# A change to a kernel

A Trainium2 kernel in Tile. Each change is traced through the code before it is run; then its result is given, and at the end why.

## The inputs

From the reference program:

~~~python
D_MODEL = 1024
BATCH = 1
SEQ = 512
DEPTH = 1
N_META = 16
EPS = 1e-6
DA_HEADS = 4
DA_HEAD_DIM = 64
DA_V_DIM = 2 * DA_HEAD_DIM
DA_WIDTH = DA_HEADS * DA_V_DIM
ROPE_THETA = 500000.0
ROPE_DIM = DA_HEAD_DIM // 4
Q_BLOCK = 128
GLA_HEADS = 4
GLA_DK = 64
GLA_DV = 128
GLA_WIDTH = GLA_HEADS * GLA_DV
GLA_GATE_RANK = 16
GLA_TAU = 16.0
GLA_CHUNK = 64
MIX_WIDTH = DA_WIDTH + GLA_WIDTH
IN_SIZES = (DA_HEADS * 2 * DA_HEAD_DIM, DA_HEADS * 2 * DA_HEAD_DIM, DA_WIDTH, GLA_HEADS * GLA_DK, GLA_HEADS * GLA_DK, GLA_WIDTH, GLA_WIDTH, GLA_GATE_RANK, GLA_GATE_RANK)
IN_WIDTH = sum(IN_SIZES)
PEER_HEADS = 8
PEER_NKEYS = 128
PEER_EXPERTS = PEER_NKEYS * PEER_NKEYS
PEER_KEY_DIM = 128
PEER_TOPK = 16
PEER_BLOCK = 256
kernel_name = 'hymba_diffattn_gla_peer_encoder'
_drawn_inputs = setup_inputs
def setup_inputs(seed: int = 0) -> dict:
    key = jax.random.key(seed)
    ks = jax.random.split(key, 24)
    nrm = lambda k, shape, s: jax.random.normal(k, shape, jnp.float32) * s
    gain = lambda k, shape: 1.0 + 0.02 * jax.random.normal(k, shape, jnp.float32)
    return {
        'x': nrm(ks[0], (BATCH, SEQ, D_MODEL), 1.0),
        'meta_tokens': nrm(ks[1], (N_META, D_MODEL), 1.0),
        'ln1_w': gain(ks[2], (DEPTH, D_MODEL)),
        'w_in': nrm(ks[3], (DEPTH, D_MODEL, IN_WIDTH), D_MODEL ** -0.5),
        'da_lambda_q1': nrm(ks[4], (DEPTH, DA_HEAD_DIM), 0.1),
        'da_lambda_k1': nrm(ks[5], (DEPTH, DA_HEAD_DIM), 0.1),
        'da_lambda_q2': nrm(ks[6], (DEPTH, DA_HEAD_DIM), 0.1),
        'da_lambda_k2': nrm(ks[7], (DEPTH, DA_HEAD_DIM), 0.1),
        'da_subln_w': gain(ks[8], (DEPTH, DA_V_DIM)),
        'gla_gate_w2_f': nrm(ks[9], (DEPTH, GLA_GATE_RANK, GLA_HEADS * GLA_DK), GLA_GATE_RANK ** -0.5),
        'gla_gate_b_f': nrm(ks[10], (DEPTH, GLA_HEADS * GLA_DK), 0.1),
        'gla_gate_w2_b': nrm(ks[11], (DEPTH, GLA_GATE_RANK, GLA_HEADS * GLA_DK), GLA_GATE_RANK ** -0.5),
        'gla_gate_b_b': nrm(ks[12], (DEPTH, GLA_HEADS * GLA_DK), 0.1),
        'gla_norm_w': gain(ks[13], (DEPTH, GLA_DV)),
        'w_out': nrm(ks[14], (DEPTH, MIX_WIDTH, D_MODEL), MIX_WIDTH ** -0.5),
        'ln2_w': gain(ks[15], (DEPTH, D_MODEL)),
        'peer_w_q': nrm(ks[16], (DEPTH, D_MODEL, PEER_HEADS * 2 * PEER_KEY_DIM), D_MODEL ** -0.5),
        'peer_sub_keys': nrm(ks[17], (DEPTH, PEER_HEADS, 2, PEER_NKEYS, PEER_KEY_DIM), PEER_KEY_DIM ** -0.5),
        'peer_u': nrm(ks[18], (DEPTH, PEER_EXPERTS, D_MODEL), D_MODEL ** -0.5),
        'peer_v': nrm(ks[19], (DEPTH, PEER_EXPERTS, D_MODEL), PEER_HEADS ** -0.5),
        'final_norm_w': gain(ks[20], (D_MODEL,)),
    }
def setup_inputs(seed=0):
    import zlib
    import numpy as np
    out = dict(_drawn_inputs(seed))
    spreads = {}
    factors = {'da_subln_w': 31.382,
     'gla_gate_b_f': 2.972,
     'gla_gate_b_b': 3.164,
     'gla_norm_w': 44.652,
     'final_norm_w': 25.839,
     'ln2_w': 18.465}
    for name, (base, spread) in spreads.items():
        noise = np.random.default_rng([zlib.crc32(name.encode()), seed]).standard_normal(out[name].shape)
        drawn = base * np.exp(spread * noise) if base else spread * noise
        out[name] = jnp.asarray(drawn.astype(out[name].dtype))
    for name, factor in factors.items():
        out[name] = (out[name] * factor).astype(out[name].dtype)
    return out
~~~

## The kernel

This version passes the check below. Parts that the changes do not touch are left out, as marked.

~~~python
import math
from contextlib import ExitStack
import numpy as np
import concourse.bass as bass
import concourse.tile as tile
from concourse import mybir
F32 = mybir.dt.float32
F32R = mybir.dt.float32r
F16 = mybir.dt.float16
BF = mybir.dt.bfloat16
I32 = mybir.dt.int32
I16 = mybir.dt.int16
U32 = mybir.dt.uint32
AF = mybir.ActivationFunctionType
ALU = mybir.AluOpType
AX = mybir.AxisListType
SYNC = mybir.DependencyInfo(mybir.DependencyClass.Sync, mybir.DependencyReason.DATA)
PSUM = bass.MemoryType.PSUM
DRAM = bass.MemoryType.DRAM
P = 128
D = 1024
KD = D // P
T = 512
NT = T // P
NM = 16
TM = T + NM
EPS = 1e-6
H = 4
LAM0 = 0.2
PH = 8
NK = 128
TOPK = 16
NE = NK * NK
LEVELS = [64, 32, 16, 8, 4, 2, 1]
ND = T - P
GS = 2.0 ** 14
SB = 3
AHEAD = 2
LAG = 4
GP = 0
GA = 5
NSTG = 2
ET = 3
VR = 5
VG = 6
RA = 0.9
RV = 0.5
RUV = 2.8
LA = 72
NCAND = 80
G1 = 8
ATAG = "aagp"
BL = 32
OB = 8
def _emit(ctx, tc, I, out, dbg=None, stop=None):
    nc = tc.nc
    dbg = dbg or {}
    def dump(name, src):
        if name in dbg:
            nc.sync.dma_start(out=dbg[name], in_=src)
    cst = ctx.enter_context(tc.tile_pool(name="cst", bufs=1))
    stm = ctx.enter_context(tc.tile_pool(name="stm", bufs=3))
    big = ctx.enter_context(tc.tile_pool(name="big", bufs=1))
    drm = ctx.enter_context(tc.tile_pool(name="drm", bufs=1, space=DRAM))
    psum = {}
    def bank(shape=(P, 512), tag="a"):
        pool, bufs = psum[tag]
        return pool.tile(list(shape), F32, name="bank" + tag, tag="bank" + tag, bufs=bufs)
    def load_c(name, shape, dt=F32):
        t_ = cst.tile(list(shape), dt, name=name)
        nc.sync.dma_start(out=t_, in_=I[name])
        return t_
    def load_b(name, n):
        t_ = cst.tile([P, n], F32, name=name)
        nc.sync.dma_start(out=t_, in_=I[name].to_broadcast([P, n]))
        return t_
    def stream(src, bufs=SB, eng=None):
        raw = stm.tile([P, 1024], F32, name="raw", tag="raw", bufs=3)
        nc.sync.dma_start(out=raw, in_=src)
        hi = stm.tile([P, 1024], F32R, name="hi", tag="hi", bufs=bufs)
        nc.scalar.copy(hi, raw)
        lo = stm.tile([P, 1024], F32R, name="lo", tag="lo", bufs=bufs)
        (eng or nc.vector).tensor_sub(lo, raw, hi.bitcast(F32))
        return hi, lo
    plan, ready = [], []
    def nxt():
        while plan and len(ready) < AHEAD + 1:
            ready.append(stream(*plan.pop(0)))
        return ready.pop(0)
    def mm3(o, ah, al, bh, bl, start, stop):
        nc.tensor.matmul(o, lhsT=ah, rhs=bh, start=start, stop=False)
        nc.tensor.matmul(o, lhsT=ah, rhs=bl, start=False, stop=False)
        return nc.tensor.matmul(o, lhsT=al, rhs=bh, start=False, stop=stop)
    def split(hi, lo, src):
        nc.scalar.copy(hi, src)
        nc.vector.tensor_sub(lo, src, hi.bitcast(F32))
    def rstd(dst, ss, n):
        nc.scalar.activation(dst, ss, AF.Ln, scale=1.0 / n, bias=eps[:dst.shape[0]])
        nc.scalar.activation(dst, dst, AF.Exp, scale=-0.5)
        nc.vector.tensor_scalar(ss, ss, 1.0 / n, EPS, op0=ALU.mult, op1=ALU.add)
        nc.vector.tensor_mul(ss, ss, dst)
        nc.vector.tensor_mul(ss, ss, dst)
        nc.vector.tensor_scalar(ss, ss, -0.5, 1.5, op0=ALU.mult, op1=ALU.add)
        nc.vector.tensor_mul(dst, dst, ss)
    nc.scalar.preload_act_table_set("natural_log_exp_and_others")
    ident = load_c("ident", [P, P])
    eps = cst.tile([P, 1], F32, name="eps")
    nc.vector.memset(eps, EPS)
    hn0 = cst.tile([P, D], F32, name="hn0")
    acc0 = cst.tile([P, D], F32, name="acc0")
    idx = cst.tile([P, NK], I32, name="idx")
    sact = cst.tile([P, NK], F32, name="sact")
    gate0 = cst.tile([P, PH, TOPK], F32, name="gate0")
    ln2 = cst.tile([P, KD], F32, name="ln2")
    nc.sync.dma_start(out=ln2, in_=I["ln2"])
    io16 = cst.tile([P, TOPK], F32, name="io16")
    nc.sync.dma_start(out=io16, in_=I["iota"][:, :TOPK].to_broadcast([P, TOPK]))
    act_hi = big.tile([P, KD, TM], F32R, name="act_hi", tag="act_hi")
    act_lo = big.tile([P, KD, TM], F32R, name="act_lo", tag="act_lo")
    hT_d = drm.tile([P, KD, ND], F32, name="hT_d")
    W_d = drm.tile([P, ND // BL, NK, BL], F32, name="W_d")
    A_d = drm.tile([P, NK, ND], F32, name="A_d")
    front = ExitStack()
    psf = front.enter_context(tc.tile_pool(name="psf", bufs=1, space=PSUM))
    psum.update(a=(psf, 4), g=(psf, 2), p=(psf, 2))
    f1 = front.enter_context(tc.tile_pool(name="f1", bufs=1))
    f2 = front.enter_context(tc.tile_pool(name="f2", bufs=2))
    def te(name, shape, dt=F32):
        return f2.tile(list(shape), dt, name=name, tag="te", bufs=3)
    def tg(name, shape, dt=F32):
        return f2.tile(list(shape), dt, name=name, tag="tg", bufs=7)
    def tq(name, shape, dt=F32):
        return f2.tile(list(shape), dt, name=name, tag="tq", bufs=4)
    def fx(name, shape, tag, dt=F32):
        return f1.tile(list(shape), dt, name=name, tag=tag)
    def top16(a, ai, sc):
        nc.vector.max(a[:, 0:8], sc)
        nc.vector.max_index(ai[:, 0:8], a[:, 0:8], sc)
        nc.vector.match_replace(sc, a[:, 0:8], sc, -3.0e38)
        nc.vector.max(a[:, 8:16], sc)
        nc.vector.max_index(ai[:, 8:16], a[:, 8:16], sc)
    def topk2(tsv_, tiv_, sm, cand, tf, eq, zs):
        ts_ = tsv_.rearrange("p (h c) r -> p h c r", c=2)
        ti_ = tiv_.rearrange("p (h c) r -> p h c r", c=2)
        nc.vector.tensor_copy(tf, ti_)
        nc.vector.tensor_add(cand[:, :, 0:16], ts_[:, :, 1, :], ts_[:, :, 0, 0:1].to_broadcast([P, PH, 16]))
        nc.vector.tensor_add(cand[:, :, 16:72].rearrange("p h (a b) -> p h a b", b=8),
                             ts_[:, :, 1, None, 0:8].to_broadcast([P, PH, 7, 8]),
                             ts_[:, :, 0, 1:8, None].to_broadcast([P, PH, 7, 8]))
        nc.vector.tensor_add(cand[:, :, 72:80], ts_[:, :, 0, 8:16], ts_[:, :, 1, 0:1].to_broadcast([P, PH, 8]))
        bsv = sm("bsv")
        bp = sm("bp", U32)
        for h in range(PH):
            top16(bsv[:, h, :], bp[:, h, :], cand[:, h, :])
        gate = sm("gate")
        nc.vector.tensor_sub(gate, bsv, bsv[:, :, 0:1].to_broadcast([P, PH, TOPK]))
        nc.scalar.activation(gate, gate, AF.Exp)
# ... lines 158 to 176 left out
        for j, pos in enumerate((rf, cf)):
# ... lines 178 to 185 left out
            res.append(o)
        return gate, res[0], res[1]
    anchors = []
    GB = 32
    def gather(src, hk):
        r = gat[0]()
        g = nc.gpsimd.indirect_dma_start(out=r, out_offset=None, in_=src,
                                         in_offset=bass.IndirectOffsetOnAxis(ap=idx[:, hk:hk + 1], axis=0))
        if len(anchors) > 2:
            tc.add_manual_dep(g.ins, anchors[-3], SYNC, reason="pace")
        return r
    pend = []
    lag = [LAG]
    def use():
        half, hk, r = pend.pop(0)
        if half:
            nc.vector.scalar_tensor_tensor(acc0, r, sact[:, hk:hk + 1], acc0, op0=ALU.mult, op1=ALU.add)
            return
        nc.vector.tensor_tensor_reduce(r, r, hn0, scale=1.0, scalar=0.0, op0=ALU.mult, op1=ALU.add,
                                       accum_out=sact[:, hk:hk + 1])
        if hk % GB == GB - 1:
            w = slice(hk + 1 - GB, hk + 1)
            nc.scalar.activation(sact[:, w], sact[:, w], AF.Gelu)
            nc.vector.tensor_mul(sact[:, w], sact[:, w], gate0.rearrange("p h r -> p (h r)")[:, w])
    def flush():
        while pend:
            use()
    def sparse():
        for half in range(2):
            for hk in range(NK):
                if len(pend) > lag[0]:
                    use()
                pend.append((half, hk, gather(I["uv"[half]], hk)))
                yield
        flush()
# ... lines 221 to 225 left out
    for t in range(1, NT + 1):
        r = P if t < NT else NM
        nc.sync.dma_start(out=xt_[t][:r], in_=I["x"][t * P:(t + 1) * P, :] if t < NT else I["meta"])
    for t in range(NT + 1):
        r = P if t < NT else NM
        xt = xt_[t]
        ss = f2.tile([P, 1], F32, name="ss")
        xn = te("xn", [P, D])
        nc.scalar.activation(xn[:r], xt[:r], AF.Square, accum_out=ss[:r])
        rs = f2.tile([P, 1], F32, name="rs")
        rstd(rs[:r], ss[:r], D)
        nc.vector.scalar_tensor_tensor(xn[:r], xt[:r], rs[:r], ln1[:r], op0=ALU.mult, op1=ALU.mult)
        for hf in range(2):
            b = bank((P, 4, P))
            for k in range(4):
                kk = hf * 4 + k
# ... lines 242 to 248 left out
    rot = f1.tile([P, P], F32, name="rot")
# ... lines 250 to 255 left out
    def gemm_t(m, meta):
        hi, lo = nxt()
        hi = hi.rearrange("p (k m) -> p k m", m=P)
        lo = lo.rearrange("p (k m) -> p k m", m=P)
        b = bank(tag="g")
        bm = bank(tag="g") if meta else None
        for k in range(KD):
            mm3(b[:m], hi[:, k, :m], lo[:, k, :m], act_hi[:, k, :T], act_lo[:, k, :T], k == 0, k == KD - 1)
            if meta:
                mm3(bm[:m, :NM], hi[:, k, :m], lo[:, k, :m], act_hi[:, k, T:], act_lo[:, k, T:], k == 0, k == KD - 1)
        return b, bm
    def proj_rope(c, meta, name):
        n = TM if meta else T
        b, bm = gemm_t(P, meta)
        raw = tq("rraw", [P, TM])
        nc.scalar.copy(raw[:, :T], b)
        if meta:
            nc.scalar.copy(raw[:, T:], bm[:, :NM])
        br = bank(tag="p")
        nc.tensor.matmul(br, lhsT=rot, rhs=raw[:, :T], start=True, stop=True)
        if meta:
            brm = bank(tag="p")
            nc.tensor.matmul(brm[:, :NM], lhsT=rot, rhs=raw[:, T:], start=True, stop=True)
        dst = f1.tile([P, n], F32, name=name)
        nc.vector.tensor_mul(dst[:, :T], br, rops[:, :T])
        if meta:
            nc.vector.tensor_mul(dst[:, T:], brm[:, :NM], rops[:, T:])
        nc.gpsimd.tensor_mul(raw[:, :n], raw[:, :n], ropc[:, :n])
        nc.vector.tensor_add(dst, dst, raw[:, :n])
        return dst
    def proj_half(c0, n, evac):
        parts = [nxt() for c in range(2)]
        for t in range(n):
            r = P if t < NT else NM
            cols = slice(t * P, t * P + r)
            b = bank(tag="g")
            for k in range(KD):
                hi, lo = parts[k // 4]
                w = slice((k % 4) * 256, (k % 4) * 256 + 256)
                mm3(b[:r, :256], act_hi[:, k, cols], act_lo[:, k, cols], hi[:, w], lo[:, w], k == 0, k == KD - 1)
            evac(t, r, b[:r, :256])
    lam4 = fx("lam4", [P, 4, 64], "S0")
    nc.sync.dma_start(out=lam4.rearrange("p a b -> p (a b)"), in_=I["lam"].to_broadcast([P, 256]))
    lsum = f1.tile([P, 2], F32, name="lsum")
    ljunk = fx("ljunk", [P, 64], "S1")
    for j in range(2):
        nc.vector.tensor_tensor_reduce(ljunk, lam4[:, 2 * j, :], lam4[:, 2 * j + 1, :], scale=1.0, scalar=0.0,
                                       op0=ALU.mult, op1=ALU.add, accum_out=lsum[:, j:j + 1])
    nc.scalar.activation(lsum, lsum, AF.Exp)
    nlam = f1.tile([P, 1], F32, name="nlam")
    nc.vector.tensor_sub(nlam, lsum[:, 1:2], lsum[:, 0:1])
    nc.vector.tensor_scalar(nlam, nlam, -LAM0, None, op0=ALU.add)
    subw = f1.tile([P, P], F32, name="subw")
    nc.sync.dma_start(out=subw, in_=I["subln"].to_broadcast([P, P]))
    nc.vector.tensor_scalar(subw, subw, 1.0 - LAM0, None, op0=ALU.mult)
    glan = f1.tile([P, P], F32, name="glan")
    nc.sync.dma_start(out=glan, in_=I["glan"].to_broadcast([P, P]))
    mixa = fx("mixa", [P, 4, T], "mixa")
    mixb = fx("mixb", [P, 4, T], "mixb")
    def attn_meta():
        smeta = tg("smeta", [P, 2, NT, H, NM])
        for c in range(2):
            rows = slice(64 * c, 64 * c + 64)
            b = bank((P, NT, H, NM))
            for qt in range(NT):
                for h in range(H):
                    nc.tensor.matmul(b[:, qt, h, :], lhsT=qT[h][rows, qt * P:(qt + 1) * P], rhs=kT[h][rows, T:],
                                     start=True, stop=True)
            nc.scalar.copy(smeta[:, c], b)
        return smeta
    def attn_unit(qt, h, da, tag="a"):
        qc = slice(qt * P, (qt + 1) * P)
        s = [bank(tag=tag), bank(tag=tag)]
        sm = smeta[:, :, qt, h, :]
        for c in range(2):
            rows = slice(64 * c, 64 * c + 64)
            nc.tensor.matmul(s[c], lhsT=qT[h][rows, qc], rhs=kT[h][rows, :T], start=True, stop=True)
        mx = f2.tile([P, 4], F32, name="mx")
        for c in range(2):
            nc.vector.tensor_reduce(mx[:, c:c + 1], s[c], axis=AX.X, op=ALU.max)
        nc.vector.tensor_reduce(mx[:, 2:4], sm, axis=AX.X, op=ALU.max)
        nb = f2.tile([P, 2], F32, name="nb")
        nc.vector.tensor_max(nb, mx[:, 0:2], mx[:, 2:4])
        nc.vector.tensor_scalar(nb, nb, -0.125, None, op0=ALU.mult)
        pr = te("pr", [P, 2, TM])
        z = f2.tile([P, 4], F32, name="zz")
        for c in range(2):
            nc.scalar.activation(pr[:, c, :T], s[c], AF.Exp, bias=nb[:, c:c + 1], scale=0.125,
                                 accum_out=z[:, c:c + 1])
            nc.scalar.activation(pr[:, c, T:], sm[:, c, :], AF.Exp, bias=nb[:, c:c + 1], scale=0.125,
                                 accum_out=z[:, 2 + c:3 + c])
        zt = f2.tile([P, 2], F32, name="zt")
        nc.vector.tensor_add(zt, z[:, 0:2], z[:, 2:4])
        rz = f2.tile([P, 2], F32, name="rz")
        nc.vector.reciprocal(rz, zt)
        sf = f2.tile([P, 1], F32, name="sf")
        nc.vector.scalar_tensor_tensor(sf, zt[:, 0:1], nlam, rz[:, 1:2], op0=ALU.mult, op1=ALU.mult)
        nc.vector.scalar_tensor_tensor(pr[:, 0, :], pr[:, 1, :], sf, pr[:, 0, :], op0=ALU.mult, op1=ALU.add)
        bt = s[0].rearrange("p (t n) -> p t n", n=P)
        btm = s[1][:, :P]
        bo = s[1][:, P:2 * P]
        for t in range(NT):
            nc.tensor.transpose(out=bt[:, t, :], in_=pr[:, 0, t * P:(t + 1) * P], identity=ident)
        nc.tensor.transpose(out=btm[:NM, :P], in_=pr[:, 0, T:], identity=ident)
        aT = tg("aT", [P, 5, P])
        nc.scalar.copy(aT[:, :4, :], bt)
        nc.vector.tensor_copy(aT[:NM, 4, :], btm[:NM, :P])
        for t in range(NT + 1):
            r = P if t < NT else NM
            nc.tensor.matmul(bo, lhsT=aT[:r, t, :], rhs=vN[t][:r, h * P:(h + 1) * P], start=(t == 0), stop=(t == NT))
        nc.scalar.activation(da[:, h, :], bo, AF.Copy, scale=rz[:, 0:1])
    def attn_fin(qt, da):
        ss = f2.tile([P, H], F32, name="ss4")
        y = tg("dy", [P, H, P])
        for h in range(H):
            nc.vector.tensor_tensor_reduce(y[:, h, :], da[:, h, :], da[:, h, :], scale=1.0, scalar=0.0,
                                           op0=ALU.mult, op1=ALU.add, accum_out=ss[:, h:h + 1])
        rs = f2.tile([P, H], F32, name="rs4")
        rstd(rs, ss, P)
        for h in range(H):
            nc.vector.scalar_tensor_tensor(y[:, h, :], da[:, h, :], rs[:, h:h + 1], subw, op0=ALU.mult, op1=ALU.mult)
        dump(f"da{qt}", y)
        b = bank((P, H, P))
        for h in range(H):
            nc.tensor.transpose(out=b[:, h, :], in_=y[:, h, :], identity=ident)
        nc.scalar.copy(mixa[:, :, qt * P:(qt + 1) * P], b)
    w2 = tg("w2", [32, 512])
    nc.sync.dma_start(out=w2, in_=I["w2"])
    gb = f1.tile([P, 4], F32, name="gb")
    nc.sync.dma_start(out=gb, in_=I["gb"])
    msk = f1.tile([P, len(LEVELS), P], I16, name="msk")
    nc.sync.dma_start(out=msk, in_=I["msk"])
    ones = f1.tile([P, P + 1], F32, name="ones")
    nc.vector.memset(ones, 1.0)
    zT = tg("zT", [32, TM])
    b, bm = gemm_t(32, True)
    nc.scalar.copy(zT[:, :T], b[:32])
    nc.scalar.copy(zT[:, T:], bm[:32, :NM])
    def proj_g(c, meta, scale, name):
        b, bm = gemm_t(P, meta)
        o = f1.tile([P, TM if meta else T], F32, name=name)
        nc.scalar.activation(o[:, :T], b, AF.Copy, scale=scale)
        if meta:
            nc.scalar.activation(o[:, T:], bm[:, :NM], AF.Copy, scale=scale)
        return o
    gk = [proj_g(8 + c, True, 1.0, f"gk{c}") for c in range(2)]
    gq = [proj_g(10 + c, False, 0.125, f"gq{c}") for c in range(2)]
    def proj_gv(pair):
        gv = fx(f"gv{pair}", [P, NT + 1, 256], "gvs")
        def ev(t, r, b):
            nc.scalar.copy(gv[:r, t, :], b)
        proj_half(4 + 2 * pair, NT + 1, ev)
        return gv
    def proj_gr(pair):
        gr = fx(f"gr{pair}", [P, NT, 256], "grs")
        def ev(t, r, b):
            e = tq("sil", [P, 2, 256])
            nc.scalar.activation(e[:, 0], b, AF.Exp, scale=-1.0)
            nc.vector.tensor_scalar(e[:, 0], e[:, 0], 1.0, None, op0=ALU.add)
            nc.vector.reciprocal(e[:, 0], e[:, 0])
            nc.vector.tensor_mul(e[:, 1], e[:, 0], b)
            nc.gpsimd.tensor_mul(gr[:, t, :].rearrange("p (h v) -> p h v", h=2),
                                 e[:, 1].rearrange("p (h v) -> p h v", h=2), glan[:, None, :].to_broadcast([P, 2, P]))
        proj_half(8 + 2 * pair, NT, ev)
        return gr
    def log_gate(dr, pair, n0, n1, garr):
        n = n1 - n0
        b = bank()
        nc.tensor.matmul(b[:, :n], lhsT=w2[:, dr * 256 + pair * P:dr * 256 + pair * P + P], rhs=zT[:, n0:n1],
                         start=True, stop=True)
        bias = gb[:, dr * 2 + pair:dr * 2 + pair + 1]
        a = tg("lga", [P, T])
        nc.scalar.activation(a[:, :n], b[:, :n], AF.Abs, bias=bias)
        nc.scalar.activation(a[:, :n], a[:, :n], AF.Exp, scale=-1.0)
        nc.scalar.activation(a[:, :n], a[:, :n], AF.Ln, bias=1.0)
        m = tg("lgm", [P, T])
        nc.vector.tensor_scalar(m[:, :n], b[:, :n], bias, 0.0, op0=ALU.add, op1=ALU.min)
        c = max(1, n // P)
# ... lines 434 to 437 left out
    def gla_pair(pair):
        gv = proj_gv(pair) if pair == 0 else None
        pre = []
        for dr in range(2):
            g = tg("garr", [P, 4, P + 1])
            log_gate(dr, pair, 0, T, g)
            pf = f1.tile([P, 4, P + 1], F32, name=f"pre{dr}")
# ... lines 445 to 448 left out
        gm = f2.tile([P, 1, NM + 1], F32, name="gm")
        log_gate(0, pair, T, TM, gm)
        Fm = f2.tile([P, NM + 1], F32, name="Fm")
        nc.vector.tensor_tensor_scan(Fm, ones[:, :NM + 1], gm[:, 0, :], 0.0, op0=ALU.mult, op1=ALU.add)
        dump(f"Fi{pair}", Fi)
        dump(f"Bi{pair}", Bi)
        AT = [fx(f"AT{hh}", [P, 4, P], f"AT{hh}") for hh in range(2)]
        def pairmm(q_, k_, hh):
            rows = slice(64 * hh, 64 * hh + 64)
            b = bank((P, 4, P))
            for c in range(4):
                cs = slice(c * P, (c + 1) * P)
                nc.tensor.matmul(b[:, c, :], lhsT=k_[rows, cs], rhs=q_[rows, cs], start=True, stop=True)
            return b
        for hh in range(2):
            b = pairmm(gq[pair], gk[pair], hh)
            nc.scalar.activation(AT[hh], b, AF.Copy, scale=2.0)
        for li, s in enumerate(LEVELS):
            ef = te("ef", [P, 2, T])
            nb = P // (2 * s)
            E = ef[:, 0, :].rearrange("p (c b w s) -> p c b w s", c=4, b=nb, w=2)
            Fv = ef[:, 1, :].rearrange("p (c b w s) -> p c b w s", c=4, b=nb, w=2)
            vf = Fi[:, :, 1:].rearrange("p c (b w s) -> p c b w s", b=nb, w=2)
            vb = Bi[:, :, :P].rearrange("p c (b w s) -> p c b w s", b=nb, w=2)
            sh = [P, 4, nb, s]
            fm = vf[:, :, :, 0, s - 1:s].to_broadcast(sh)
            bm_ = vb[:, :, :, 1, 0:1].to_broadcast(sh)
# ... lines 476 to 486 left out
        for hh in range(2):
            dump(f"AT{pair}{hh}", AT[hh])
        gv = proj_gv(pair) if pair else gv
        gr = proj_gr(pair)
        yield
        qx, st = [], []
        for dr in range(2):
            A = pre[dr]
            ef = te("ef", [P, 2, T])
            E = ef[:, 0, :].rearrange("p (c w) -> p c w", c=4)
            Fv = ef[:, 1, :].rearrange("p (c w) -> p c w", c=4)
            tot = A[:, :, P:].to_broadcast([P, 4, P])
            if dr == 0:
                nc.scalar.activation(E, A[:, :, 1:], AF.Exp, scale=1.0 / 16.0)
                nc.vector.tensor_sub(Fv, tot, A[:, :, 1:])
                nc.scalar.activation(Fv, Fv, AF.Exp, scale=1.0 / 16.0)
            else:
                nc.scalar.activation(Fv, A[:, :, :P], AF.Exp, scale=1.0 / 16.0)
                nc.vector.tensor_sub(E, tot, A[:, :, :P])
                nc.scalar.activation(E, E, AF.Exp, scale=1.0 / 16.0)
            dt = f2.tile([P, 4], F32, name="dtot")
            nc.scalar.activation(dt, A[:, :, P], AF.Exp, scale=1.0 / 16.0)
            q_ = tg("qx", [P, T])
            nc.vector.tensor_mul(q_, ef[:, 0, :], gq[pair])
            nc.vector.tensor_mul(ef[:, 1, :], ef[:, 1, :], gk[pair][:, :T])
            qx.append(q_)
            b = bank((P, 4, P))
            for c in range(4):
                nc.tensor.transpose(out=b[:, c, :], in_=ef[:, 1, c * P:(c + 1) * P], identity=ident)
            kn = tg("kn", [P, 4, P])
            nc.scalar.copy(kn, b)
            S = fx(f"S{dr}", [P, 4, P], f"S{dr}")
            if dr == 0:
                em = f2.tile([P, NM], F32, name="em")
                nc.vector.tensor_sub(em, Fm[:, NM:].to_broadcast([P, NM]), Fm[:, 1:])
                nc.scalar.activation(em, em, AF.Exp, scale=1.0 / 16.0)
                nc.vector.tensor_mul(em, em, gk[pair][:, T:])
                bm2 = bank()
                nc.tensor.transpose(out=bm2[:NM, :P], in_=em, identity=ident)
                kmn = f2.tile([NM, P], F32, name="kmn")
                nc.scalar.copy(kmn, bm2[:NM, :P])
                b = bank()
                nc.tensor.matmul(b[:, :256], lhsT=kmn, rhs=gv[:NM, NT, :], start=True, stop=True)
                for hh in range(2):
                    r = slice(64 * hh, 64 * hh + 64)
                    nc.vector.tensor_copy(S[r, 0, :], b[r, hh * P:hh * P + P])
                order = [(0, 1), (1, 2), (2, 3)]
            else:
                order = [(3, 2), (2, 1), (1, 0)]
            for n_, (c, c1) in enumerate(order):
                b = bank()
                nc.tensor.matmul(b[:, :256], lhsT=kn[:, c, :], rhs=gv[:, c, :], start=True, stop=True)
                for hh in range(2):
                    r = slice(64 * hh, 64 * hh + 64)
                    if dr == 1 and n_ == 0:
                        nc.vector.tensor_copy(S[r, c1, :], b[r, hh * P:hh * P + P])
                    else:
                        nc.vector.scalar_tensor_tensor(S[r, c1, :], S[r, c, :], dt[r, c:c + 1],
                                                       b[r, hh * P:hh * P + P], op0=ALU.mult, op1=ALU.add)
            st.append(S)
            yield
        for hh in range(2):
            h = pair * 2 + hh
            r = slice(64 * hh, 64 * hh + 64)
            hc = slice(hh * P, hh * P + P)
            b = bank((P, 4, P))
            for c in range(4):
                cs = slice(c * P, c * P + P)
# ... lines 555 to 557 left out
                nc.tensor.matmul(b[:, c, :], lhsT=qx[0][r, cs], rhs=st[0][r, c, :], start=False, stop=True)
            go = tg("go", [P, 4, P])
            nc.scalar.copy(go, b)
            y = tg("gy", [P, 4, P])
            ss = f2.tile([P, 4], F32, name="ss4")
            for c in range(4):
                nc.vector.tensor_tensor_reduce(y[:, c, :], go[:, c, :], go[:, c, :], scale=1.0, scalar=0.0,
                                               op0=ALU.mult, op1=ALU.add, accum_out=ss[:, c:c + 1])
            rs = f2.tile([P, 4], F32, name="rs4")
            rstd(rs, ss, P)
            for c in range(4):
                nc.vector.scalar_tensor_tensor(y[:, c, :], go[:, c, :], rs[:, c:c + 1], gr[:, c, hc],
                                               op0=ALU.mult, op1=ALU.mult)
            dump(f"go{h}", y)
            b = bank((P, 4, P))
            for c in range(4):
                nc.tensor.transpose(out=b[:, c, :], in_=y[:, c, :], identity=ident)
            nc.scalar.copy(mixb[:, h, :], b.rearrange("p c n -> p (c n)"))
            yield
    for _ in gla_pair(0):
        pass
    vN = [f1.tile([P, 512], F32, name=f"vN{t}") for t in range(NT + 1)]
    for hf in range(2):
        def evv(t, r, b):
            nc.scalar.copy(vN[t][:r, hf * 256:hf * 256 + 256], b)
        proj_half(2 * hf, NT + 1, evv)
    kT = [proj_rope(c, True, f"kT{c}") for c in range(4)]
    qT = [proj_rope(4 + c, False, f"qT{c}") for c in range(4)]
    for h in range(H):
        dump(f"kT{h}", kT[h])
        dump(f"qT{h}", qT[h])
    for t in range(NT):
        dump(f"vN{t}", vN[t])
    gla1 = gla_pair(1)
    for _ in range(G1):
        next(gla1)
    smeta = attn_meta()
    da = None
    for u in range(NT * H):
        if u % H == 0:
            da = tg("da", [P, H, P])
        attn_unit(u // H, u % H, da, ATAG[u % len(ATAG)])
        if u % H == H - 1:
            attn_fin(u // H, da)
        next(gla1, None)
    mtag = [f"kT{c}" for c in range(4)] + [f"qT{c}" for c in range(4)]
    mtag += ["vN0", "vN1", "vN2", "vN3", "gk0", "gk1", "gq0", "gq1"]
    mixs = []
    for k in (4, 5, 6, 7, 0, 1, 2, 3):
        mh = fx(f"mixh{k}", [P, T], mtag[2 * k], F32R)
        ml = fx(f"mixl{k}", [P, T], mtag[2 * k + 1], F32R)
        split(mh, ml, (mixa, mixb)[k // 4][:, k % 4, :])
        mixs.append((k, mh, ml))
    hTt = [fx("hTa", [P, 4, T], "mixa"), fx("hTb", [P, 4, T], "mixb")]
    hT = [hTt[c // 4][:, c % 4, :] for c in range(KD)]
    bs = bank()
    def wo_post(c, b):
        hc = hT[c]
        nc.scalar.copy(hc, b)
        nc.sync.dma_start(out=hT_d[:, c, :], in_=hc[:, P:])
        sq = tq("sq", [P, T])
        nc.scalar.activation(sq, b, AF.Square)
        nc.tensor.matmul(bs, lhsT=ones[:, :P], rhs=sq, start=(c == 0), stop=(c == KD - 1))
    prev = None
    for c in range(KD):
        hi, lo = nxt()
        hi = hi.rearrange("p (k m) -> p k m", m=P)
        lo = lo.rearrange("p (k m) -> p k m", m=P)
        xr = tq("xr", [P, NT, P])
        nc.sync.dma_start(out=xr, in_=I["x"][:, c * P:(c + 1) * P].rearrange("(t p) d -> p t d", p=P))
        b = bank(tag="g")
        for j, (k, mh, ml) in enumerate(mixs):
            mm3(b, hi[:, k, :], lo[:, k, :], mh, ml, j == 0, j == KD - 1)
# ... lines 631 to 638 left out
    def nat0(dst):
        for hf in range(2):
            b = bank((P, 4, P), tag="p")
            for k in range(4):
                nc.tensor.transpose(out=b[:, k, :], in_=hT[hf * 4 + k][:, :P], identity=ident)
            nc.scalar.copy(dst[:, hf * 512:hf * 512 + 512], b.rearrange("p k n -> p (k n)"))
    nat0(acc0)
    rsb = tq("rsb", [P, T])
    rss = tq("rss", [P, T])
    nc.scalar.copy(rss, bs)
    rstd(rsb, rss, D)
    hn_hi = big.tile([P, KD, T], F32R, name="hn_hi", tag="act_hi")
    hn_lo = big.tile([P, KD, T], F32R, name="hn_lo", tag="act_lo")
# ... lines 652 to 657 left out
    if stop == "front":
        return
    psd = ctx.enter_context(tc.tile_pool(name="psd", bufs=1, space=PSUM))
    psum.update(a=(psd, 6), g=(psd, 2))
    w1 = ctx.enter_context(tc.tile_pool(name="w1", bufs=1))
    w2p = ctx.enter_context(tc.tile_pool(name="w2p", bufs=2))
    mid = ExitStack()
    wk = mid.enter_context(tc.tile_pool(name="wk", bufs=1))
    wk2 = mid.enter_context(tc.tile_pool(name="wk2", bufs=2))
    keys = wk.tile([P, 2 * PH, NK], F32, name="keys", tag="k8", bufs=2)
    nc.sync.dma_start(out=keys, in_=I["keys"])
    ioh = wk.tile([P, NK], F16, name="ioh")
    iof = wk.tile([P, NK], F32, name="iof")
    nc.sync.dma_start(out=iof, in_=I["iota"].to_broadcast([P, NK]))
    nc.vector.tensor_copy(ioh, iof)
    tsv = wk.tile([P, NT, 2 * PH, TOPK], F32, name="tsv")
    tiv = wk.tile([P, NT, 2 * PH, TOPK], U32, name="tiv")
    for hp in range(2 * PH):
        hi, lo = nxt()
        hi = hi.rearrange("p (k m) -> p k m", m=P)
        lo = lo.rearrange("p (k m) -> p k m", m=P)
        b = bank()
        for k in range(KD):
            mm3(b, hi[:, k, :], lo[:, k, :], hn_hi[:, k, :], hn_lo[:, k, :], k == 0, k == KD - 1)
        pq = wk.tile([P, T], F32, name="pq", tag="p2k", bufs=4)
        nc.scalar.copy(pq, b)
        b = bank((P, NT, NK), tag="g")
        for t in range(NT):
            nc.tensor.matmul(b[:, t, :], lhsT=pq[:, t * P:(t + 1) * P], rhs=keys[:, hp, :], start=True, stop=True)
        sc = wk.tile([P, NT, NK], F32, name="sc", tag="p2k", bufs=4)
        nc.scalar.copy(sc, b)
        for t in range(NT):
            top16(tsv[:, t, hp, :], tiv[:, t, hp, :], sc[:, t, :])
    sp = sparse()
    gat = [None]
    gat[0] = lambda: wk.tile([P, D], F32, name="gat", tag="gat", bufs=GA)
    def topk2w(t):
        def sm(name, dt=F32):
            return wk2.tile([P, PH, TOPK], dt, name="sm_" + name)
        return topk2(tsv[:, t], tiv[:, t], sm, wk2.tile([P, PH, NCAND], F32, name="cand"),
                     wk2.tile([P, PH, 2, TOPK], BF, name="tf"),
                     wk.tile([P, PH, TOPK, TOPK], BF, name="eq", tag="gat", bufs=GA), wk2.tile([P, PH], F32, name="zs"))
    if stop == "topk":
        for t in range(NT):
# ... lines 702 to 704 left out
            dump(f"i2{t}", b)
        return
    def res_tile(vp_, c2):
        hr = vp_.tile([P, 2, ND], F32, name="hr", tag="vraw", bufs=VR)
        nc.sync.dma_start(out=hr, in_=hT_d[:, 2 * c2:2 * c2 + 2, :])
        return hr
    def wbuild():
        g, a, b_ = topk2w(0)
# ... lines 713 to 717 left out
        for t in range(1, NT):
            g, a, b_ = topk2w(t)
            tr = bank((P, 3, P))
            for j, s_ in enumerate((g, a, b_)):
                nc.tensor.transpose(out=tr[:, j, :], in_=s_.rearrange("p h r -> p (h r)"), identity=ident)
            gT = wk2.tile([P, P], F32, name="gT")
            nc.scalar.activation(gT, tr[:, 0, :], AF.Copy, scale=GS)
            iT = wk2.tile([P, 2, P], F16, name="iT")
            nc.scalar.copy(iT, tr[:, 1:3, :])
            gh = wk2.tile([P, P], F16, name="gh")
            nc.vector.tensor_copy(gh, gT)
            gl = wk2.tile([P, P], F32, name="gl")
            nc.vector.tensor_sub(gl, gT, gh)
            yield 16.0
            for n0 in range(0, P, BL):
                stg = wk.tile([P, NK, BL], F32, name="stg", bufs=NSTG)
                for q0 in range(0, BL, OB):
# ... lines 735 to 737 left out
                    o12 = wk.tile([P, 2, OB, NK], F16, name="o12", tag="k8", bufs=2)
                    nc.vector.tensor_tensor(o12, iT[:, :, ms, None].to_broadcast(sh),
                                            ioh[:, None, None, :].to_broadcast(sh), op=ALU.is_equal)
                    ol = wk2.tile([P, OB, NK], F16, name="ol")
                    nc.gpsimd.tensor_mul(ol, o12[:, 0], gl[:, ms, None].to_broadcast([P, OB, NK]))
                    for q1 in range(0, OB, 4):
                        b = bank((P, 4, NK))
                        for q2 in range(4):
                            q_ = q1 + q2
                            nn = slice(m0 + q_, m0 + q_ + 1)
                            oh = wk2.tile([P, NK], F16, name="oh", bufs=6)
# ... lines 749 to 755 left out
    U, V = {}, {}
    def u_split(i):
        if i < NK and i not in U:
            U[i] = stream(I["uT"][i], eng=nc.gpsimd if i < LA and i % 3 == 2 else None)
    def v_split(i):
        if i < NK and i not in V:
            raw = vp.tile([P, 1024], F32, name="vraw", tag="vraw", bufs=VR)
            nc.sync.dma_start(out=raw, in_=I["v"][i * P:(i + 1) * P, :])
            vhl = vp.tile([P, 2, 1024], F32R, name="vhl", bufs=3)
            V[i] = vhl[:, 0, :], vhl[:, 1, :]
            split(V[i][0], V[i][1], raw)
    def u_tile(i, spill):
# ... lines 768 to 770 left out
        ul = ul.rearrange("p (k m) -> p k m", m=P)
        b = bank(tag="g")
        for k in range(KD):
            m = mm3(b[:, :ND], uh[:, k, :], ul[:, k, :], hn_hi[:, k, P:], hn_lo[:, k, P:], k == 0, k == KD - 1)
        if spill:
            anchors.append(m.ins.name)
        act = w1.tile([P, ND], F32, name="act", bufs=3)
        nc.scalar.activation(act, b[:, :ND], AF.Gelu)
        if spill:
            nc.scalar.dma_start(out=A_d[:, i, :], in_=act)
        return act
    WI = 4
    vacc = []
    def v_tile(i, act, wt):
        gs_ = w2p.tile([P, ND], F32, name="gs_", tag="p2k", bufs=4)
        nc.vector.tensor_mul(gs_.rearrange("p (b n) -> p b n", n=BL), act.rearrange("p (b n) -> p b n", n=BL), wt)
        gh_ = w2p.tile([P, ND], F32R, name="gh_")
        gl_ = w2p.tile([P, ND], F32R, name="gl_")
# ... lines 789 to 802 left out
    def pull(n):
        credit[0] += n
        while credit[0] >= 1.0:
            credit[0] -= 1.0
            next(sp, None)
    def v_init():
        flush()
        mid.close()
        vp_ = ctx.enter_context(tc.tile_pool(name="vp", bufs=1))
        gat[0] = lambda: vp_.tile([P, D], F32, name="gat", tag="gat", bufs=VG)
        lag[0] = VG - 1
        vacc.extend([bank() for _ in range(2)] for _ in range(NT - 1))
        for c2 in range(KD // 2):
            hr = res_tile(vp_, c2)
            for cc in range(2):
                c = 2 * c2 + cc
                for t in range(NT - 1):
                    nc.tensor.matmul(vacc[t][c // 4][:, (c % 4) * P:(c % 4 + 1) * P],
                                     lhsT=hr[:, cc, t * P:(t + 1) * P], rhs=ident, start=(c % 4 == 0), stop=False,
                                     skip_group_check=True)
        return vp_
    WA = {}
    def w_load(b):
        if b * WI < NK and b not in WA:
            wa = vp.tile([P, 2, WI, ND], F32, name="wa", bufs=3)
            wt = wa[:, 0].rearrange("p w n -> p (w n)").rearrange("p (b w n) -> p b w n", w=WI, n=BL)
            nc.sync.dma_start(out=wt, in_=W_d[:, :, b * WI:b * WI + WI, :])
            if b * WI < LA:
                nc.sync.dma_start(out=wa[:, 1], in_=A_d[:, b * WI:b * WI + WI, :])
            WA[b] = wt, wa[:, 1]
# ... lines 833 to 837 left out
    for i in range(LA):
# ... lines 839 to 852 left out
        if 6 <= i < LA - ET - GP or i >= LA - ET:
            pull(RA)
    acts = {}
    for i in range(NK):
# ... lines 857 to 863 left out
        wt, sa = WA[i // WI]
        v_tile(i, acts.pop(i) if i >= LA else sa[:, i % WI, :], wt[:, :, i % WI, :])
        v_split(i + 2)
        pull(RV if i < LA else RUV)
    for _ in sp:
        pass
    fnw = vp.tile([P, D], F32, name="fnw", tag="gat", bufs=VG)
    nc.sync.dma_start(out=fnw, in_=I["fnw"].to_broadcast([P, D]))
    def finish(t, src):
        o = vp.tile([P, D], F32, name="fo", tag="gat", bufs=VG)
        ss = w2p.tile([P, 2], F32, name="fss")
        for j, s_ in enumerate(src):
            nc.scalar.activation(o[:, j * 512:j * 512 + 512], s_, AF.Square, accum_out=ss[:, j:j + 1])
        rs = w2p.tile([P, 1], F32, name="frs")
        nc.vector.tensor_add(ss[:, 0:1], ss[:, 0:1], ss[:, 1:2])
        rstd(rs, ss[:, 0:1], D)
        for j, s_ in enumerate(src):
            w = slice(j * 512, j * 512 + 512)
            nc.vector.scalar_tensor_tensor(o[:, w], s_, rs, fnw[:, w], op0=ALU.mult, op1=ALU.mult)
        nc.sync.dma_start(out=out[t * P:(t + 1) * P, :], in_=o)
    finish(0, (acc0[:, :512], acc0[:, 512:]))
    for t in range(1, NT):
        finish(t, vacc[t - 1])
def _lay(inp):
# ... lines 888 to 890 left out
    def tcols(c0, n=P):
        return w[:, c0:c0 + n].reshape(KD, P, n).transpose(1, 0, 2)
    o = {}
    o["x"] = a["x"][0]
# ... lines 895 to 927 left out
    o["v"] = a["peer_v"][0]
    pos = np.concatenate([np.arange(NM, TM), np.arange(NM)]).astype(f)
    inv = np.power(f(500000.0), -np.arange(0, 16, 2, dtype=f) / f(16)).astype(f)
    ang = (pos[:, None] * inv[None, :]).astype(f)
    cs, sn = np.cos(ang).astype(f), np.sin(ang).astype(f)
    rc, rs = np.ones((P, TM), f), np.zeros((P, TM), f)
    rot = np.zeros((P, P), f)
    for c in range(2):
        for j in range(8):
            d0 = 64 * c + j
            rc[d0] = rc[d0 + 8] = cs[:, j]
            rs[d0] = rs[d0 + 8] = sn[:, j]
            rot[d0 + 8, d0] = -1.0
            rot[d0, d0 + 8] = 1.0
    o["ropc"], o["rops"], o["rot"] = rc, rs, rot
    m = np.zeros((P, len(LEVELS), P), np.int16)
    ii = np.arange(P)
    for li, s in enumerate(LEVELS):
        same = (ii[:, None] // (2 * s)) == (ii[None, :] // (2 * s))
# ... lines 947 to 952 left out
def kernel(**inputs):
    import concourse.bacc as bacc
    from concourse.bass_utils import run_bass_kernel_spmd
    arrays = _lay(inputs)
    nc = bacc.Bacc("TRN2", target_bir_lowering=False, num_devices=1)
    I = {k: nc.dram_tensor(k, v.shape, mybir.dt.from_np(v.dtype), kind="ExternalInput").ap() for k, v in arrays.items()}
    out = nc.dram_tensor("out", (T, D), F32, kind="ExternalOutput").ap()
    with tile.TileContext(nc) as tc, ExitStack() as ctx:
        _emit(ctx, tc, I, out)
    r = run_bass_kernel_spmd(nc, [arrays], core_ids=[0])
    return r.results[0]["out"].reshape(1, T, D)
~~~

## The check

Each version is built for the chip and then run in the instruction-level simulator with its race detector on. The run must end, and the outputs must be finite and agree with the reference within bounds. A version can fail by a data race, a semaphore race, a deadlock, NaN or inf, wrong values, a read of memory that it has not written, or a refusal by the build. The simulator fills memory that was never written with NaN and refuses most reads of bytes that still belong to an earlier tile. Tile gives a tile its slot at its first write; tiles of one tag take their slots in the order in which the code first writes them, while other ready work may be reordered; a deadlock over slots is found when the kernel is built.

## Change 1, to the kernel above

~~~diff
--- before.py
+++ after.py
@@ -38,18 +38,20 @@
 AHEAD = 2
 LAG = 4
 GP = 0
+TG = 6
+TQ = 6
 GA = 5
 NSTG = 2
 ET = 3
 VR = 5
 VG = 6
-RA = 0.9
+RA = 1.0
 RV = 0.5
 RUV = 2.8
 LA = 72
 NCAND = 80
 G1 = 8
-ATAG = "aagp"
+ATAG = "gpgpgpgpagapagap"
 BL = 32
 OB = 8
 def _emit(ctx, tc, I, out, dbg=None, stop=None):
@@ -128,9 +130,9 @@
     def te(name, shape, dt=F32):
         return f2.tile(list(shape), dt, name=name, tag="te", bufs=3)
     def tg(name, shape, dt=F32):
-        return f2.tile(list(shape), dt, name=name, tag="tg", bufs=7)
+        return f2.tile(list(shape), dt, name=name, tag="tg", bufs=TG)
     def tq(name, shape, dt=F32):
-        return f2.tile(list(shape), dt, name=name, tag="tq", bufs=4)
+        return f2.tile(list(shape), dt, name=name, tag="tq", bufs=TQ)
     def fx(name, shape, tag, dt=F32):
         return f1.tile(list(shape), dt, name=name, tag=tag)
     def top16(a, ai, sc):
@@ -313,7 +315,7 @@
     mixa = fx("mixa", [P, 4, T], "mixa")
     mixb = fx("mixb", [P, 4, T], "mixb")
     def attn_meta():
-        smeta = tg("smeta", [P, 2, NT, H, NM])
+        smeta = f1.tile([P, 2, NT, H, NM], F32, name="smeta")
         for c in range(2):
             rows = slice(64 * c, 64 * c + 64)
             b = bank((P, NT, H, NM))
@@ -330,25 +332,25 @@
         for c in range(2):
             rows = slice(64 * c, 64 * c + 64)
             nc.tensor.matmul(s[c], lhsT=qT[h][rows, qc], rhs=kT[h][rows, :T], start=True, stop=True)
-        mx = f2.tile([P, 4], F32, name="mx")
+        mx = f2.tile([P, 4], F32, name="mx", bufs=4)
         for c in range(2):
             nc.vector.tensor_reduce(mx[:, c:c + 1], s[c], axis=AX.X, op=ALU.max)
         nc.vector.tensor_reduce(mx[:, 2:4], sm, axis=AX.X, op=ALU.max)
-        nb = f2.tile([P, 2], F32, name="nb")
+        nb = f2.tile([P, 2], F32, name="nb", bufs=4)
         nc.vector.tensor_max(nb, mx[:, 0:2], mx[:, 2:4])
         nc.vector.tensor_scalar(nb, nb, -0.125, None, op0=ALU.mult)
         pr = te("pr", [P, 2, TM])
-        z = f2.tile([P, 4], F32, name="zz")
+        z = f2.tile([P, 4], F32, name="zz", bufs=4)
         for c in range(2):
             nc.scalar.activation(pr[:, c, :T], s[c], AF.Exp, bias=nb[:, c:c + 1], scale=0.125,
                                  accum_out=z[:, c:c + 1])
             nc.scalar.activation(pr[:, c, T:], sm[:, c, :], AF.Exp, bias=nb[:, c:c + 1], scale=0.125,
                                  accum_out=z[:, 2 + c:3 + c])
-        zt = f2.tile([P, 2], F32, name="zt")
+        zt = f2.tile([P, 2], F32, name="zt", bufs=4)
         nc.vector.tensor_add(zt, z[:, 0:2], z[:, 2:4])
-        rz = f2.tile([P, 2], F32, name="rz")
+        rz = f2.tile([P, 2], F32, name="rz", bufs=4)
         nc.vector.reciprocal(rz, zt)
-        sf = f2.tile([P, 1], F32, name="sf")
+        sf = f2.tile([P, 1], F32, name="sf", bufs=4)
         nc.vector.scalar_tensor_tensor(sf, zt[:, 0:1], nlam, rz[:, 1:2], op0=ALU.mult, op1=ALU.mult)
         nc.vector.scalar_tensor_tensor(pr[:, 0, :], pr[:, 1, :], sf, pr[:, 0, :], op0=ALU.mult, op1=ALU.add)
         bt = s[0].rearrange("p (t n) -> p t n", n=P)
@@ -357,25 +359,26 @@
         for t in range(NT):
             nc.tensor.transpose(out=bt[:, t, :], in_=pr[:, 0, t * P:(t + 1) * P], identity=ident)
         nc.tensor.transpose(out=btm[:NM, :P], in_=pr[:, 0, T:], identity=ident)
-        aT = tg("aT", [P, 5, P])
-        nc.scalar.copy(aT[:, :4, :], bt)
-        nc.vector.tensor_copy(aT[:NM, 4, :], btm[:NM, :P])
+        aT = tq("aT", [P, 4, P])
+        aTm = f2.tile([NM, P], F32, name="aTm", bufs=3)
+        nc.scalar.copy(aT, bt)
+        nc.vector.tensor_copy(aTm, btm[:NM, :P])
         for t in range(NT + 1):
-            r = P if t < NT else NM
-            nc.tensor.matmul(bo, lhsT=aT[:r, t, :], rhs=vN[t][:r, h * P:(h + 1) * P], start=(t == 0), stop=(t == NT))
+            nc.tensor.matmul(bo, lhsT=aT[:, t, :] if t < NT else aTm, rhs=vN[t][:P if t < NT else NM, h * P:(h + 1) * P],
+                             start=(t == 0), stop=(t == NT))
         nc.scalar.activation(da[:, h, :], bo, AF.Copy, scale=rz[:, 0:1])
     def attn_fin(qt, da):
-        ss = f2.tile([P, H], F32, name="ss4")
-        y = tg("dy", [P, H, P])
+        ss = f2.tile([P, H], F32, name="ss4a")
+        y = tq("dy", [P, H, P])
         for h in range(H):
             nc.vector.tensor_tensor_reduce(y[:, h, :], da[:, h, :], da[:, h, :], scale=1.0, scalar=0.0,
                                            op0=ALU.mult, op1=ALU.add, accum_out=ss[:, h:h + 1])
-        rs = f2.tile([P, H], F32, name="rs4")
+        rs = f2.tile([P, H], F32, name="rs4a")
         rstd(rs, ss, P)
         for h in range(H):
             nc.vector.scalar_tensor_tensor(y[:, h, :], da[:, h, :], rs[:, h:h + 1], subw, op0=ALU.mult, op1=ALU.mult)
         dump(f"da{qt}", y)
-        b = bank((P, H, P))
+        b = bank((P, H, P), tag="g")
         for h in range(H):
             nc.tensor.transpose(out=b[:, h, :], in_=y[:, h, :], identity=ident)
         nc.scalar.copy(mixa[:, :, qt * P:(qt + 1) * P], b)
@@ -595,7 +598,7 @@
     da = None
     for u in range(NT * H):
         if u % H == 0:
-            da = tg("da", [P, H, P])
+            da = tq("da", [P, H, P])
         attn_unit(u // H, u % H, da, ATAG[u % len(ATAG)])
         if u % H == H - 1:
             attn_fin(u // H, da)
~~~

### Trace

1. The diff in order.
 - Constants: new `TG = 6` and `TQ = 6`; `RA` goes from 0.9 to 1.0; `ATAG` goes from 4 letters to "gpgpgpgpagapagap".
 - `tg` goes from 7 slots to `TG`, and `tq` from 4 slots to `TQ`.
 - `smeta` leaves tag tg for its own `f1` tile.
 - `mx`, `nb`, `zz`, `zt`, `rz`, `sf` go to 4 slots each.
 - `aT` shrinks to [P, 4, P] and moves to tq. Its meta block becomes `aTm`, [16, 128], 3 slots. The matmul's `lhsT` picks between them.
 - `attn_fin` uses `ss4a`, `rs4a`, `dy` in tq, and a bank of tag g. `da` moves to tq.

2. `ATAG` and the PSUM banks. The string has 16 letters and there are NT*H = 16 units, so `u % len(ATAG)` gives g p g p g p g p a g a p a g a p. The `front` pool holds a = 4, g = 2, p = 2, which is 8 banks. A unit takes two banks of its tag, so a g or p unit fills that tag. Can it block itself? It allocates only `s[0]` and `s[1]`; `bt`, `btm` and `bo` are views of those two. The third request of the tag comes from a later unit or from `attn_fin`.

3. Slot order on g, by hand. u=0 takes both g banks and frees them at `nc.scalar.activation(da[:, h, :], bo, ...)` and `nc.scalar.copy(aT, bt)`. u=2 takes them again. At u=3 (tag p) `attn_fin(0)` takes one g bank after u=2 frees it, and needs `da` from u=0 to 3, all earlier. u=4 then takes g after `nc.scalar.copy(mixa..., b)`. A middle case is u=8 on a and u=9 on g, which follow `attn_fin(1)` at u=7. The last is u=15 on p, then fin(3) on g, then the `wo` loop's `bank(tag="g")`. Every wait points to earlier code, so no cycle forms. The printed rest of `gla_pair` after its gate projections uses only `bank()` of tag a, one or two live of 4.

4. Accumulation bits inside `s[1]`. `bo` starts with start=True at t=0 and shares the bank with `btm`. The Trainium skill says a first matmul clears the bits of the whole bank on the written quadrants, not the data, and that matmuls complete in program order. Both transposes precede `bo`, nothing else in that bank accumulates, and `btm` data survives until `tensor_copy(aTm, ...)` reads it. The bytes of `bo` are disjoint (columns 128 to 255). The vector read of that bank and the PE writes are ordered by Tile's same-bank tracking; besides, the last `bo` matmul depends on `aTm`.

5. `aT` and `aTm` contents. `bt` is [P, 4, P] and the copy fills all of `aT`. `btm[:NM, :P]` is written by the transpose of [128, 16] and fills all of `aTm`. For t=4 the operands are `lhsT=aTm` [16, 128] and `rhs=vN[4][:16, ...]`, both contracting 16 partitions from partition 0, and `vN[4]` is written on `[:r]` with r = 16. For t<4, `aT[:, t, :]` pairs with 128 rows of `vN[t]`. No unwritten byte is read, and both operands are fp32 in SBUF, legal for PE.

6. Is tag tq deep enough for `da`, `aT` and `dy`? First writes run aT(u0), da0, aT(u1), aT(u2), aT(u3), dy, aT(u4), da1. `da0` lives until dy is computed; each aT dies with its `bo` matmuls. The minimum need is da + aT or da + dy, against 6. Earlier users `sil` and `rraw` have died or die with their own readers. Later users `xr`, `sq`, `rsb`, `rss` come after, and they lived within 4. No circular wait appears.

7. Does dropping tg to 6 starve `gla_pair(0)`? Long-lived tiles are `w2` and `zT`, both read by `log_gate` for pair 1, so 4 slots remain. During the gates: `lga`, `lgm`, `garr` make 5 in all. In the dr loop: w2, zT, qx0, kn0, qx1, kn1 make 6 even if kn0 is still live, and kn0 is freed by its state matmuls. In the hh loop: w2, zT, qx0, qx1, go, gy make exactly 6. The second `go` waits for the first, whose last reader writes the first `gy`, which already holds a slot; so it moves on. For pair 1, w2 and zT die after its gates, and smeta, da, aT, dy no longer compete, so its tail has more room than before. The level loop's lines 476 to 486 are left out; any tg tile there has 4 slots free beside w2 and zT, and the number it needs cannot be read.

8. `smeta` as an `f1` tile: created once in `attn_meta()`, with the two halves `smeta[:, c]` written by `nc.scalar.copy` before any unit. Its name clashes with no other. `ss4a` and `rs4a` likewise separate attention from the GLA's `ss4` and `rs4`; both are written before use, `ss` by accum_out for h = 0 to 3.

9. Space. tg's largest tile was the old aT, 5*128*4 = 2560; now `zT` at 2112 is the largest printed one. tg: 7*2560 = 17920 becomes 6*2112 = 12672. tq: 4*2112 = 8448 becomes 12672. smeta adds 2048, aTm 3*512 = 1536, the six small names 6*2*32 = 384, the new ss4a and rs4a 128. Net growth is 3072 bytes. Printed parts: cst 10368, stm 36864, big 33792, f2 about 42 KB, f1 about 79 KB without the unprinted `ln1`, `xt_`, `ropc`, `rops`. That gives about 203 thousand bytes; with 4224 for the rope tables about 207 thousand of about 212,800. Lines 221 to 225 are not printed, so whether ln1 and xt_ share tags is unseen and the exact total cannot be formed. A space refusal stays a residual risk.

10. `RA = 1.0`. Pulls run for i = 6 to 68 and 69 to 71, 66 trips, so about 66 gathers instead of 59, still in half 0 (hk < 128). `pend` holds at most 5 against `GA` = 5: `use()` is emitted before the sixth gather. Could `eq`, which shares tag gat, lock with five pending rows? It waits for a `use()` later in code, but that `use()` needs only its gathered row, `hn0` and `sact`, never eq's result for t >= 1, so it can be scheduled ahead. The peak of pending rows is the same at either rate. `v_init` flushes before `mid.close()`. `anchors[-3]` is read only when `len(anchors) > 2`. The Gelu windows of 32 columns follow hk, not the rate, and `for _ in sp` drains the rest.

11. Weighing. No certain fault is met. The riskiest access is the tg rotation at exactly 6 in `gla_pair(0)`, closed by `gy` being obtainable without freeing `go`; next is the two-bank g unit, closed by `attn_fin` depending only on earlier units. What stays open is the SBUF total and the unprinted level lines. The forecast is a pass.

Verdict before the run: it passes the check (chance of passing: 82 in 100).

### Result

The version passed the check.

## Why change 1 passed

A near version deadlocked:

~~~text
DeadlockException: Deadlock detected!
Tile gy_1083 (needed by I-1085, InstCustomDveAnt from kernel.py::567) is waiting for a slot of tag 'tg' of pool 'f2' (bufs=5); all of that tag's slots are held by go_1081, qx_1005, qx_1046, w2_257, zT_265.
Tile hi_2070 (needed by I-2071, InstTensorCopy from kernel.py::83) is waiting for a slot of tag 'hi' (without tag= or offset=, a tile's tag is its name) of pool 'stm' (bufs=3); all of that tag's slots are held by hi_1786, hi_1825, hi_2064.
[cut]
~~~

From that version to this one:

~~~diff
--- before.py
+++ after.py
@@ -39,5 +39,5 @@
 LAG = 4
 GP = 0
-TG = 5
+TG = 6
 TQ = 6
 GA = 5
@@ -316,5 +316,5 @@
     mixb = fx("mixb", [P, 4, T], "mixb")
     def attn_meta():
-        smeta = tg("smeta", [P, 2, NT, H, NM])
+        smeta = f1.tile([P, 2, NT, H, NM], F32, name="smeta")
         for c in range(2):
             rows = slice(64 * c, 64 * c + 64)
@@ -369,10 +369,10 @@
         nc.scalar.activation(da[:, h, :], bo, AF.Copy, scale=rz[:, 0:1])
     def attn_fin(qt, da):
-        ss = f2.tile([P, H], F32, name="ss4")
+        ss = f2.tile([P, H], F32, name="ss4a")
         y = tq("dy", [P, H, P])
         for h in range(H):
             nc.vector.tensor_tensor_reduce(y[:, h, :], da[:, h, :], da[:, h, :], scale=1.0, scalar=0.0,
                                            op0=ALU.mult, op1=ALU.add, accum_out=ss[:, h:h + 1])
-        rs = f2.tile([P, H], F32, name="rs4")
+        rs = f2.tile([P, H], F32, name="rs4a")
         rstd(rs, ss, P)
         for h in range(H):
~~~

The tightest place is tag `tg` at the tail of `gla_pair(0)`. In the `for hh in range(2)` loop four tiles stay held: `w2` and `zT`, which `log_gate` reads again for pair 1, and both `qx`, whose matmuls run for hh=0 and hh=1. `go = tg("go", [P, 4, P])` takes a fifth slot. `go` is last read by the `scalar_tensor_tensor` that writes `y`, and `y = tg("gy", [P, 4, P])` is first written before that, by `tensor_tensor_reduce`. So `go` cannot leave before `gy` has a slot, and six are needed.

`TG = 6` supplies exactly six. The near version had `TG = 5`, and its message names the five holders: `go_1081, qx_1005, qx_1046, w2_257, zT_265`, with `gy_1083` waiting. The second line, `hi_2070`, is likely a consequence: the weight stream stalls behind the blocked code.

The deciding rule, that a slot returns only after the tile's last accessor, comes from the code's tile lifetimes and the message. `smeta`, still in `tg` in the near version, was not yet written at the blocked point if the ids belong to pair 0, which the two live `w2`/`zT` likely show; its move and the renamed `ss4a`/`rs4a` are not what this message concerns.

On a chip. No chip run of this version is shown, and a pass in the simulator leaves that open.

The trace in hindsight. The forecast was right. Step 7 decided it: it listed w2, zT, qx0, qx1, go, gy as exactly six, the same five holders and waiter the message names. Step 2's "The string has 16 letters" recounts as 16, and its tags are listed correctly. Step 9's 3072 recounts: -5248 + 4224 + 2048 + 1536 + 384 + 128 = 3072. Step 10's 66 trips recount as 63 + 3. The result settles the space total in step 9 and the level loop's unseen tg use in step 7, both resting on left-out lines.

To carry over. When a change lowers a shared tag's `bufs`, count at each stage the tiles still to be read later plus a tile and the successor that its own last reader writes.
